# A change to a kernel

A Trainium2 kernel in Tile. Each change is traced through the code before it is run; then its result is given, and at the end why.

## The inputs

From the reference program:

~~~python
D_MODEL = 1024
BATCH = 1
SEQ = 1024
DEPTH = 2
GRID_W = 64
CTX_LEN = 256
N_EVEN = (DEPTH + 1) // 2
N_ODD = DEPTH // 2
D_FF = 4 * D_MODEL
N_MOD = 6
EPS = 1e-6
F32 = jnp.float32
MLA_HEADS = 8
MLA_NOPE = 64
MLA_ROPE = 32
MLA_V = 64
MLA_QK = MLA_NOPE + MLA_ROPE
MLA_Q_RANK = 3 * D_MODEL // 8
MLA_KV_RANK = D_MODEL // 4
ROPE_THETA = 10000.0
Q_BLOCK = 128
GLA_HEADS = 4
GLA_DK = 64
GLA_DV = 128
GLA_GATE_RANK = 16
GLA_GATE_NORM = 16.0
GLA_CHUNK = 64
GDN_HEADS = 8
GDN_DK = 64
GDN_DV = 128
GDN_CONV = 3
GDN_CHUNK = 64
EVEN_SPLITS = (MLA_Q_RANK, MLA_KV_RANK, MLA_ROPE,
               GLA_HEADS * GLA_DK, GLA_HEADS * GLA_DK, GLA_HEADS * GLA_DV, GLA_HEADS * GLA_DV,
               2 * GLA_GATE_RANK)
EVEN_IN = 2240
MIX_WIDTH = MLA_HEADS * MLA_V + GLA_HEADS * GLA_DV
GDN_QKV = 2 * GDN_HEADS * GDN_DK + GDN_HEADS * GDN_DV
ODD_SPLITS = (GDN_QKV, GDN_HEADS * GDN_DV, 2 * GDN_HEADS, 2 * GDN_HEADS)
ODD_IN = 3104
GDN_WIDTH = GDN_HEADS * GDN_DV
def setup_inputs(seed: int = 0) -> dict:
    key = jax.random.key(seed)
    ks = iter(jax.random.split(key, 40))
    nrm = lambda shape, scale: jax.random.normal(next(ks), shape, F32) * scale
    gain = lambda shape: 1.0 + 0.05 * jax.random.normal(next(ks), shape, F32)
    d = D_MODEL
    dt = jnp.exp(jax.random.uniform(next(ks), (N_ODD, 2, GDN_HEADS), F32, np.log(1e-3), np.log(1e-1)))
    return {
        "x": nrm((BATCH, SEQ, d), 1.0),
        "c": nrm((BATCH, d), 1.0),
        "ctx": nrm((BATCH, CTX_LEN, d), 1.0),
        "c_ctx": nrm((d,), 1.0),
        "ada_w": nrm((DEPTH, d, N_MOD * d), 0.5 * d ** -0.5),
        "ada_b": nrm((DEPTH, N_MOD * d), 0.02),
        "norm1_w": gain((DEPTH, d)),
        "norm2_w": gain((DEPTH, d)),
        "mlp_w1": nrm((DEPTH, d, D_FF), d ** -0.5),
        "mlp_w2": nrm((DEPTH, D_FF, d), D_FF ** -0.5),
        "even_w_in": nrm((N_EVEN, d, EVEN_IN), d ** -0.5),
        "mla_q_norm": gain((N_EVEN, MLA_Q_RANK)),
        "mla_w_uq": nrm((N_EVEN, MLA_Q_RANK, MLA_HEADS * MLA_QK), MLA_Q_RANK ** -0.5),
        "mla_kv_norm": gain((N_EVEN, MLA_KV_RANK)),
        "mla_w_ukv": nrm((N_EVEN, MLA_KV_RANK, MLA_HEADS * (MLA_NOPE + MLA_V)), MLA_KV_RANK ** -0.5),
        "gla_gate_up": nrm((N_EVEN, 2, GLA_GATE_RANK, GLA_HEADS * GLA_DK), GLA_GATE_RANK ** -0.5),
        "gla_gate_bias": nrm((N_EVEN, 2, GLA_HEADS * GLA_DK), 0.1),
        "gla_o_norm": gain((N_EVEN, GLA_DV)),
        "even_w_out": nrm((N_EVEN, MIX_WIDTH, d), MIX_WIDTH ** -0.5),
        "gdn_w_in": nrm((N_ODD, d, ODD_IN), d ** -0.5),
        "gdn_conv_w": nrm((N_ODD, GDN_CONV, GDN_QKV), GDN_CONV ** -0.5),
        "gdn_a_log": jnp.log(jax.random.uniform(next(ks), (N_ODD, 2, GDN_HEADS), F32, 1.0, 16.0)),
        "gdn_dt_bias": dt + jnp.log(-jnp.expm1(-dt)),
        "gdn_o_norm": gain((N_ODD, GDN_DV)),
        "gdn_w_out": nrm((N_ODD, GDN_WIDTH, d), GDN_WIDTH ** -0.5),
        "final_norm": gain((d,)),
    }
def setup_inputs(seed=0):
    import zlib
    import numpy as np
    out = dict(_drawn_inputs(seed))
    spreads = {}
    factors = {'ctx': 2.806,
     'c_ctx': 2.895,
     'mla_q_norm': 8.0,
     'mla_w_uq': 3.226,
     'mla_kv_norm': 8.0,
     'gla_gate_bias': 8.0,
     'gla_o_norm': 7.385,
     'gdn_o_norm': 27.253,
     'norm2_w': 3.581}
    for name, (base, spread) in spreads.items():
        noise = np.random.default_rng([zlib.crc32(name.encode()), seed]).standard_normal(out[name].shape)
        drawn = base * np.exp(spread * noise) if base else spread * noise
        out[name] = jnp.asarray(drawn.astype(out[name].dtype))
    for name, factor in factors.items():
        out[name] = (out[name] * factor).astype(out[name].dtype)
    return out
~~~

## The kernel

This version passes the check below. Parts that the changes do not touch are left out, as marked.

~~~python
from contextlib import ExitStack
import numpy as np
import concourse.bass as bass
import concourse.tile as tile
from concourse import mybir
from concourse._compat import with_exitstack
F32 = mybir.dt.float32
F32R = mybir.dt.float32r
I32 = mybir.dt.int32
AF = mybir.ActivationFunctionType
ALU = mybir.AluOpType
AX = mybir.AxisListType
PSUM = bass.MemoryType.PSUM
DRAM = bass.MemoryType.DRAM
D = 1024
KD = D // 128
LAT = 1024
CTX = 256
T = LAT + CTX
NT = T // 128
# ... lines 21 to 24 left out
BLOCKS = [(0, 512), (512, 512), (1024, 256)]
# ... lines 26 to 28 left out
def hybrid_backbone(ctx: ExitStack, tc: tile.TileContext, a, out, taps=None):
    nc = tc.nc
    taps = taps or {}
    V, S, G, PE = nc.vector, nc.scalar, nc.gpsimd, nc.tensor
    def pool(stack, name, bufs=1, **kw):
        return stack.enter_context(tc.tile_pool(name=name, bufs=bufs, reuse_waits="tile", **kw))
# ... lines 35 to 42 left out
    def after(ins, prev):
        if prev is not None:
            tc.add_manual_dep(ins.ins, prev.ins.name,
                              mybir.DependencyInfo(mybir.DependencyClass.NoSync, mybir.DependencyReason.DATA), reason="order")
        return ins
# ... lines 48 to 73 left out
    def lane(gen, weight=1.0, front=False):
        lanes.insert(0 if front else len(lanes), (gen, weight))
        return gen
    cc = const.tile([128, KD, 2], F32, name="cc")
    nc.sync.dma_start(out=cc, in_=a["cc"])
    ident = const.tile([128, 128], F32, name="ident")
# ... lines 80 to 87 left out
    S.activation(out=sc, in_=cc, func=AF.Silu)
# ... lines 89 to 92 left out
    def ada_lane(l, mods, cols, wpool, accpool, ppool, ptag, wait=1):
        nj = cols // 128
        for m in mods:
            for u in range(m * D // cols, (m + 1) * D // cols):
# ... lines 97 to 106 left out
                for _ in range(wait):
                    yield None
                pt = ppool.tile([128, nj, 2], F32, name="adat", tag=ptag)
                for j in range(nj):
                    for c in range(2):
                        PE.matmul(pt[:, j, c:c + 1], acc[c][:, j * 128:(j + 1) * 128], ones, start=True, stop=True)
                us = slice(u * nj, (u + 1) * nj)
                V.tensor_tensor(out=mod[l][:, us, :], in0=pt, in1=adab[:, l, us].unsqueeze(2).to_broadcast([128, nj, 2]), op=ALU.add)
# ... lines 115 to 117 left out
    def ada_first(m, half, wpool, ypool, ppool):
        u = 2 * m + half
        py = ppool.tile([128, 512], F32, name="py", tag="q")
# ... lines 121 to 125 left out
        V.tensor_copy(out=y[:2], in_=py[:2])
        pt = ppool.tile([128, 4, 2], F32, name="adat", tag="q")
        for j in range(4):
            PE.matmul(pt[:, j, :], y[:2, j * 128:(j + 1) * 128], ident[:2, :2], start=True, stop=True)
        us = slice(u * 4, u * 4 + 4)
        V.tensor_tensor(out=mod[0][:, us, :], in0=pt, in1=adab[:, 0, us].unsqueeze(2).to_broadcast([128, 4, 2]), op=ALU.add)
        if m == 1:
            ada_scales(0, 0, slice(4 * half, 4 * half + 4))
    def ada_scales(l, which, ks=slice(0, KD)):
# ... lines 135 to 138 left out
    def split(src, hi, lo, lo_eng, hi_scale=None):
        if hi_scale is None:
            S.copy(out=hi, in_=src)
# ... lines 142 to 144 left out
    def load_w(src, wp, n=1024, wbufs=None, eng=None, sp=None):
        st = (sp or wp).tile([128, n], F32, name="wst", tag="wst", **({"bufs": wbufs} if wbufs else {}))
# ... lines 147 to 151 left out
    def mm3(ps, hi_w, lo_w, hi_x, lo_x, first, last):
        PE.matmul(ps, hi_w, hi_x, start=first, stop=False)
        PE.matmul(ps, hi_w, lo_x, start=False, stop=False)
        PE.matmul(ps, lo_w, hi_x, start=False, stop=last)
# ... lines 156 to 165 left out
    def rsqrt_small(p, ssq, n, dim, gain=1.0):
        m, m2, t, y = (p.tile([128, n], F32, name=x, tag=x) for x in ("rs_m", "rs_m2", "rs_t", "rs_y"))
        s0 = p.tile([128, n], I32, name="rs_s", tag="rs_s")
        g2 = gain * gain
        V.tensor_scalar(out=m, in0=ssq, scalar1=-0.5 / (dim * g2), scalar2=-0.5 * EPS / g2, op0=ALU.mult, op1=ALU.add)
        V.tensor_scalar(out=s0, in0=m.bitcast(I32), scalar1=-0.5, scalar2=1597463007.0 - 2.0 ** 22 - 2.0 ** 30, op0=ALU.mult, op1=ALU.add)
        V.tensor_scalar(out=m2, in0=m, scalar1=3.375, scalar2=None, op0=ALU.mult)
        r = s0.bitcast(F32)
        V.tensor_tensor(out=t, in0=r, in1=r, op=ALU.mult)
        V.tensor_tensor(out=t, in0=t, in1=m, op=ALU.mult)
        V.scalar_tensor_tensor(out=t, in0=t, scalar=5.0 / 3.0, in1=t, op0=ALU.add, op1=ALU.mult)
        V.scalar_tensor_tensor(out=y, in0=t, scalar=1.25, in1=r, op0=ALU.add, op1=ALU.mult)
        V.tensor_tensor(out=t, in0=y, in1=y, op=ALU.mult)
        V.tensor_tensor(out=t, in0=t, in1=m2, op=ALU.mult)
        V.scalar_tensor_tensor(out=y, in0=t, scalar=2.25, in1=y, op0=ALU.add, op1=ALU.mult)
        return y
    def rsqrt_pool(p, ssq, n, dim):
        m, t, u, y = (p.tile([128, n], F32, name=x, tag=x) for x in ("rp_m", "rp_t", "rp_u", "rp_y"))
        s0 = p.tile([128, n], I32, name="rp_s", tag="rp_s")
        G.tensor_scalar(out=m, in0=ssq, scalar1=-0.5 / dim, scalar2=-0.5 * EPS, op0=ALU.mult, op1=ALU.add)
        G.tensor_scalar(out=s0, in0=m.bitcast(I32), scalar1=-0.5, scalar2=1597463007.0 - 2.0 ** 22 - 2.0 ** 30, op0=ALU.mult, op1=ALU.add)
        r = s0.bitcast(F32)
        for _ in range(3):
# ... lines 189 to 194 left out
    def stat_lane(hs, c0, n, tp, small, pp, ptag, dim, inc=False, engs=(V, G)):
        acc = []
        for i, h in enumerate(hs):
            sq = tp.tile([128, 512], F32, name="sq", tag="t")
            S.activation(out=sq[:, :n], in_=h[:, c0:c0 + n], func=AF.Square)
            if len(acc) < (1 if inc else 2) or (inc and i == len(hs) - 1):
                acc.append(sq)
# ... lines 202 to 205 left out
        for _ in range(2 if inc else 1):
# ... lines 207 to 209 left out
        last = None
        for t in range(nt):
            for i, x in enumerate(acc):
                last = after(PE.matmul(st[:, t:t + 1], x[:, t * 128:(t + 1) * 128], ones, start=(i == 0), stop=(i == len(acc) - 1)), last)
        r = rsqrt_small(small, st[:, :nt], nt, dim)
        yield 1.2
        return r
    def spread(r, nt, pp, ptag):
        rb = pp.tile([128, 512], F32, name="rb", tag=ptag)
        for t in range(nt):
            PE.matmul(rb[:, t * 128:(t + 1) * 128], r[:, t:t + 1].to_broadcast([128, 128]), ident, start=True, stop=True)
# ... lines 221 to 224 left out
    def norm_lane(hs, c0, n, A, B, dst, tp, small, pp, ptag, r=None, inc=False, rb=None, ks=range(KD)):
        c = 0 if c0 < LAT else 1
        if r is None and rb is None:
            r = yield from stat_lane(hs, c0, n, tp, small, pp, ptag, D, inc)
# ... lines 229 to 232 left out
        for k in ks:
            hi, lo = dst(k)
            t1 = tp.tile([128, 512], F32, name="nt1", tag="t")
            V.scalar_tensor_tensor(out=t1[:, :n], in0=hs[k][:, c0:c0 + n], scalar=A[:, k, c:c + 1], in1=rb[:, :n],
# ... lines 237 to 245 left out
    class Act:
        def __init__(self):
            self.t = {}
        def add(self, p, nm, blocks):
            for c0, n in blocks:
                self.t[c0] = (n, [p.tile([128, n], F32R, name=f"{nm}h{c0}_{k}") for k in range(KD)],
                              [p.tile([128, n], F32R, name=f"{nm}l{c0}_{k}") for k in range(KD)])
        def at(self, k, c0, n):
# ... lines 254 to 257 left out
    d_gs = [dram.tile([128, T], F32, name=f"d_gs{i}") for i in range(4)]
# ... lines 259 to 263 left out
    d_mix = [dram.tile([128, T], F32, name=f"d_mix{i}") for i in range(KD)]
# ... lines 265 to 267 left out
    keep = pool(e0, "keep", side="right")
    small_t = keep.tile([128, T], F32, name="small_t")
    cq = [keep.tile([128, T], F32, name=f"cq{i}") for i in range(3)]
    ckv = [keep.tile([128, T], F32, name=f"ckv{i}") for i in range(2)]
    ksm = pool(e0, "ksm", side="right")
    lssq = ksm.tile([128, 2, NT], F32, name="lssq")
    mn_w = const.tile([128, 5], F32, name="mn_w")
    nc.sync.dma_start(out=mn_w, in_=a["mla_nw"])
    gst = ExitStack()
    ADAW = 1.3
    gla = {}
    def gla_gates(g):
        for h in range(4):
            while h and ("kn", h - 1) not in gla:
                yield None
            ab = g.sb.tile([128, T], F32, name="gab")
            mn = g.sb.tile([128, T], F32, name="gmn")
            for (c0, n) in BLOCKS:
# ... lines 286 to 296 left out
            for z in range(2):
                p0 = slice(64 * z, 64 * z + 64)
                st = -1 if z else 1
                V.tensor_tensor_scan(out=b[p0, ::st], data0=g.cm[p0], data1=mn[p0, ::st],
                                     initial=0.0, op0=ALU.mult, op1=ALU.add)
                yield 1.4
            E_ = mn
            S.activation(out=E_, in_=b, func=AF.Exp, scale=1.0 / 16.0)
            S.activation(out=b, in_=b, func=AF.Exp, scale=-1.0 / 16.0)
            yield None
            while h and ("out", h - 1) not in gla:
                yield None
# ... lines 309 to 323 stand in the diff
                pt = g.pp.tile([128, 4, 128], F32, name="pt", tag="p")
                for i in range(m):
# ... lines 326 to 332 stand in the diff
        k = g.sb.tile([128, T], F32, name="gk")
        for z in range(2):
            nc.sync.dma_start(out=q[64 * z:64 * z + 64], in_=d_gq[h // 2][r0:r0 + 64, :])
            nc.sync.dma_start(out=k[64 * z:64 * z + 64], in_=d_gk[h // 2][r0:r0 + 64, :])
        v = g.sb.tile([128, NT, 128], F32, name="gvt")
# ... lines 338 to 432 stand in the diff
        g = Gla()
        gc = pool(gst, "gc", side="right")
        g.sb = pool(gst, "g1", side="right")
        g.sm = pool(gst, "gsm", 2, side="right")
        g.pp = pool(gst, "gpp", 3, space=PSUM, side="right")
        g.gu = gc.tile([128, 4, 128], F32, name="gu")
        nc.sync.dma_start(out=g.gu[64:96], in_=a["gu"])
        g.gb = gc.tile([128, 4], F32, name="gb")
        nc.sync.dma_start(out=g.gb, in_=a["gb"])
        g.on = gc.tile([128, 1], F32, name="gon")
        nc.sync.dma_start(out=g.on, in_=a["gla_on"])
        g.cm = gc.tile([128, T], F32, name="cm")
        G.memset(g.cm, 1.0)
        G.memset(g.cm[:, 0::64], 0.0)
        g.mk = gc.tile([128, 2, 128], F32, name="mk")
        nc.sync.dma_start(out=g.mk, in_=a["gmask"])
        gla_load(g, 0)
        lane(gla_gates(g), 2.0)
        lane(gla_main(g), 2.0)
    with ExitStack() as e1:
        ap_ = pool(e1, "a0")
        a0 = Act()
        a0.add(ap_, "a0", BLOCKS)
        wp = pool(e1, "w0", 2)
        pp = pool(e1, "pp1", 5, space=PSUM)
        def dense0(chunks, blocks, rate=0.6, every=1e9, between=None, ws=None):
            ws = ws or [load_w(a["ewT"][m], wp) for m, _ in chunks]
            for b, (c0, n) in enumerate(blocks):
                for w, (_, dst) in zip(ws, chunks):
                    ps = pp.tile([128, 512], F32, name="ps", tag="p")
                    group(ps, n, KD, lambda k: colk(w, k), lambda k: a0.at(k, c0, n), rate, every)
                    dst(c0, n, ps)
                if between:
                    between(b)
        evp = pool(e1, "evd", 2)
        def to_dram(dst, func=None):
            def f(c0, n, ps):
                t = evp.tile([128, 512], F32, name="evt", tag="evt")
# ... lines 471 to 476 left out
        def to_sb(dst):
            return lambda c0, n, ps: S.copy(out=dst[:, c0:c0 + n], in_=ps[:, :n])
        with ExitStack() as e2:
            xp = pool(e2, "x0")
            tmp = pool(e2, "tmp0", 5)
            small = pool(e2, "sm0", 2)
            xs = [xp.tile([128, T], F32, name=f"x{k}") for k in range(KD)]
            def load_x(b):
                c0, n = BLOCKS[b]
                for k in range(KD):
                    nc.sync.dma_start(out=xs[k][:, c0:c0 + n], in_=a["xT"][k * 128:(k + 1) * 128, c0:c0 + n])
            def norm0(b, **kw):
                c0, n = BLOCKS[b]
                return norm_lane(xs, c0, n, A1[0], mod[0][:, 0:8, :], lambda k: a0.at(k, c0, n), tmp, small, pp, "p", **kw)
            c0, n = BLOCKS[0]
            first = [(0, to_sb(small_t)), (1, to_dram(d_gq[0])), (3, to_dram(d_gk[0]))]
            pq = pool(e2, "ppq", 3, space=PSUM)
# ... lines 494 to 501 left out
            pss = [pp.tile([128, 512], F32, name="ps", tag="p") for _ in range(2)]
            for half in range(2):
# ... lines 504 to 510 left out
                for k in range(4 * half, 4 * half + 4):
                    for w, ps in zip(ws0, pss):
                        mm3(ps[:, :n], *colk(w, k), *a0.at(k, c0, n), k == 0, k == KD - 1)
            e3.close()
            wx = pool(e2, "wx", 1)
            ws0.append(load_w(a["ewT"][3], wx))
            for (_, dst), ps in zip(first, pss):
                dst(c0, n, ps)
            nl = lane(norm0(1, r=r1))
            dense0(first[2:], BLOCKS[:1], 0.8, 1.6, None, ws0[2:])
            complete(nl)
            lane(norm0(2))
            dense0(first, BLOCKS[1:2], 0.8, 1.6, None, ws0)
            drain()
            dense0(first, BLOCKS[2:], 0.8, 1.6, None, ws0)
        with ExitStack() as e2:
            aw = pool(e2, "aw1", 5, side="right")
            ac = pool(e2, "ac1", 2, side="right")
            ada = lane(ada_lane(0, (2, 3, 4), 512, aw, ac, pp, "p", 2), ADAW)
            wn = pool(e2, "wn0", 1)
            def dense_N(dst):
                his, los = [], []
                for q in range(4):
# ... lines 534 to 538 left out
                    his.append(hi)
                    los.append(lo)
                for t in range(NT):
                    ps = pp.tile([128, 512], F32, name="ps", tag="p")
                    for k in range(KD):
                        hx, lx = a0.at(k, t * 128, 128)
# ... lines 545 to 550 left out
            dense0([(2, to_dram(d_gq[1]))], BLOCKS, 0.9)
            dense0([(4, to_dram(d_gk[1]))], BLOCKS, 0.9)
            def gv_out(t, ps):
                v = evp.tile([128, 512], F32, name="evt", tag="evt")
                S.copy(out=v, in_=ps)
# ... lines 556 to 559 left out
        def lat_stat(j, i, c0, n, sq):
            yield None
            t0, nt = c0 // 128, n // 128
# ... lines 563 to 565 left out
            dst = lssq[:, j, t0:t0 + nt]
# ... lines 567 to 571 left out
        def latent_lane(j, hs, w0, dim):
            yield None
            r = rsqrt_small(ksm, lssq[:, j], NT, dim)
            yield 1.5
            yield None
            for (c0, n) in BLOCKS:
                rb = pp.tile([128, 512], F32, name="ps", tag="p")
                for t in range(n // 128):
                    PE.matmul(rb[:, t * 128:(t + 1) * 128], r[:, c0 // 128 + t:c0 // 128 + t + 1].to_broadcast([128, 128]), ident,
                              start=True, stop=True)
                for i, x in enumerate(hs):
# ... lines 583 to 585 left out
        def latent(j, i, hs):
            def f(c0, n, ps):
                S.copy(out=hs[i][:, c0:c0 + n], in_=ps[:, :n])
                sq = evp.tile([128, 512], F32, name="evt", tag="evt")
                S.activation(out=sq[:, :n], in_=ps[:, :n], func=AF.Square)
                lane(lat_stat(j, i, c0, n, sq), front=True)
            dense0([((5, 8)[j] + i, f)], BLOCKS, 0.8, 1.6)
            if i == len(hs) - 1:
                pump(0.1)
                pump(0.1)
                lane(latent_lane(j, hs, (0, 3)[j], (384, 256)[j]))
# ... lines 597 to 609 stand in the diff
                nc.sync.dma_start(out=taps[nm][i], in_=dd[i])
    el = ExitStack()
    hip = pool(el, "hip")
    cqh = [hip.tile([128, T], F32R, name=f"cqh{i}") for i in range(3)]
    ckh = [hip.tile([128, T], F32R, name=f"ckh{i}") for i in range(2)]
    cql = [hip.tile([128, T], F32R, name=f"cql{i}") for i in range(3)]
    ckl = [hip.tile([128, T], F32R, name=f"ckl{i}") for i in range(2)]
    wp = pool(el, "wa", 2)
    def proj(m, nm, kt, xh, xl, w, pp, tag):
        hi, lo = w
        for (c0, n) in BLOCKS:
            ps = pp.tile([128, 512], F32, name="S", tag=tag)
            for k in range(kt):
                mm3(ps[:, :n], hi[:, k * 128:(k + 1) * 128], lo[:, k * 128:(k + 1) * 128],
                    xh[k][:, c0:c0 + n], xl[k][:, c0:c0 + n], k == 0, k == kt - 1)
            yield c0, n, ps[:, :n]
    with ExitStack() as e2:
        rp = pool(e2, "rope")
        cosT = rp.tile([128, LAT], F32, name="cosT")
        sinT = rp.tile([128, LAT], F32, name="sinT")
        nc.scalar.dma_start(out=cosT, in_=a["cosT"])
        nc.scalar.dma_start(out=sinT, in_=a["sinT"])
        tmp = pool(e2, "tmpq", 2)
        pp = pool(e2, "ppq", 5, space=PSUM)
        wv = [load_w(a["ukvv"][:, k * 512:(k + 1) * 512], wp, 512) for k in range(2)]
        for hs, hh, hl in ((ckv, ckh, ckl), (cq, cqh, cql)):
            for (c0, n) in BLOCKS:
                for i, x in enumerate(hs):
                    split(x[:, c0:c0 + n], hh[i][:, c0:c0 + n], hl[i][:, c0:c0 + n], (V, G)[i % 2])
        for (c0, n) in BLOCKS:
            cs = slice(c0, c0 + n)
            kp, k2 = (tmp.tile([32, 512], F32, name=x, bufs=1)[:, :n] for x in ("kp", "k2"))
            if c0 < LAT:
                V.tensor_tensor(out=kp, in0=small_t[0:32, cs], in1=cosT[0:32, cs], op=ALU.mult)
                V.tensor_tensor(out=k2, in0=small_t[32:64, cs], in1=sinT[32:64, cs], op=ALU.mult)
                G.tensor_tensor(out=kp, in0=kp, in1=k2, op=ALU.add)
            else:
                G.tensor_copy(out=kp, in_=small_t[0:32, cs])
            kph, kpl = (tmp.tile([32, 512], F32R, name=x, bufs=1)[:, :n] for x in ("kph", "kpl"))
            split(kp, kph, kpl, G)
            G.dma_start(out=d_kp[0][:, cs], in_=kph)
            G.dma_start(out=d_kp[1][:, cs], in_=kpl)
        for t in range(NT):
            ps = pp.tile([128, 512], F32, name="pv", tag="p")
            x0 = slice(t * 128, (t + 1) * 128)
# ... lines 655 to 660 left out
            S.copy(out=vo, in_=ps)
            nc.sync.dma_start(out=d_v[t * 128:(t + 1) * 128, :], in_=vo)
            pump(1.3)
        for g in range(2):
            wpe = [load_w(a["uq"][4 + g + 2 * i], wp, 384, eng=V) for i in range(2)]
            for (c0, n, p1), (_, _, p2) in zip(*(proj(0, "uq", 3, cqh, cql, w, pp, "p") for w in wpe)):
# ... lines 667 to 674 left out
                else:
                    S.copy(out=pef[:, :n], in_=p1)
# ... lines 677 to 683 left out
    gst.close()
    e0.close()
    ea = ExitStack()
    at = pool(ea, "at", side="right")
    Kh = [at.tile([97, T], F32R, name=f"Kh{i}") for i in range(3)]
    Kl = [at.tile([97, T], F32R, name=f"Kl{i}") for i in range(3)]
    Qh = [[at.tile([97, n], F32R, name=f"Qh{i}_{c0}") for c0, n in BLOCKS] for i in range(3)]
    Ql = [[at.tile([97, n], F32R, name=f"Ql{i}_{c0}") for c0, n in BLOCKS] for i in range(3)]
    Vh = [at.tile([128, NT, 128], F32R, name=f"Vh{i}") for i in range(3)]
    Vl = [at.tile([128, NT, 64], F32R, name=f"Vl{i}") for i in range(3)]
    identr = at.tile([128, 128], F32R, name="identr")
    S.copy(out=identr, in_=ident)
    for i in range(3):
        S.copy(out=Kh[i][96:97, :], in_=ident[96:97, 96:97].to_broadcast([1, T]))
        S.activation(out=Kl[i][96:97, :], in_=ident[96:97, 96:97].to_broadcast([1, T]), func=AF.Copy, scale=0.0)
        for q in Ql[i]:
            S.activation(out=q[96:97, :], in_=ident[96:97, 96:97].to_broadcast([1, q.shape[1]]), func=AF.Copy, scale=0.0)
        V.tensor_copy(out=Vh[i][:, :, 64:128], in_=ones.unsqueeze(1).to_broadcast([128, NT, 64]))
        G.dma_start(out=Kh[i][64:96, :], in_=d_kp[0])
        G.dma_start(out=Kl[i][64:96, :], in_=d_kp[1])
# ... lines 704 to 707 left out
    def stage_pools():
        apool = pool(act1_stack, "actA")
        mix.add(apool, "mx", BLOCKS[:1])
        wm[0] = pool(act1_stack, "wm", 3)
        lp[0] = pool(elp, "lo0", 3)
    def prep0(k, b, eng):
        c0, n = BLOCKS[b]
        x = lp[0].tile([128, 512], F32, name="mx_in")
        nc.sync.dma_start(out=x[:, :n], in_=d_mix[k][:, c0:c0 + n])
        if k < 4:
            r = lp[0].tile([128, 512], F32, name="mx_r", bufs=lp[1])
# ... lines 719 to 721 left out
        split(x[:, :n], *mix.at(k, c0, n), eng)
    with ExitStack() as e2:
        vp = pool(e2, "vp", 1, side="right")
        Pp = pool(e2, "Pp", 6, side="right")
        op_ = pool(e2, "op", 2, side="right")
        small = pool(e2, "sma", 4, side="right")
        ppS = pool(e2, "ppS", 5, space=PSUM)
        ppA = pool(e2, "ppA", 2, space=PSUM)
        ppR = pool(e2, "ppR", 1, space=PSUM)
        def pair_ops(m):
            sl = [(2 * m + i) % 3 for i in range(2)]
            wk, wq = load_w(a["ukvk"][m], wp, 256, eng=G if m else V), load_w(a["uq"][m], wp, 384, eng=G if m else V)
            vf = vp.tile([128, NT, 128], F32, name="vf")
# ... lines 735 to 754 left out
        def max_ops(hd, b):
            c0, n = BLOCKS[b]
            kb = BLOCKS if b < 2 else BLOCKS[2:]
# ... lines 758 to 769 left out
            for qt in range(n // 128):
                PE.matmul(pr[:, qt * 128:(qt + 1) * 128], mr[:, qt:qt + 1].to_broadcast([128, 128]), identr, start=True, stop=True)
            S.activation(out=qh[96:97, :], in_=pr[96:97, :n], func=AF.Copy, scale=-1.0)
            yield
        def pv(st):
            hd, b, j, last, ph, pl = st
            c0, n = BLOCKS[b]
# ... lines 777 to 780 left out
            PE.matmul(o[:, :n], vh[:, j, :], ph[:, :n], start=(j == (0 if b < 2 else NTL)), stop=False, skip_group_check=True)
            PE.matmul(o[0:64, :n], vl[:, j, :], ph[:, :n], start=False, stop=False, skip_group_check=True)
            PE.matmul(o[:, :n], vh[:, j, :], pl[:, :n], start=False, stop=last, skip_group_check=True)
            if last:
                ot = op_.tile([65, 512], F32, name="ot")
                S.copy(out=ot[:, :n], in_=o[0:65, :n])
                r0 = 64 * (hd % 2)
                nc.sync.dma_start(out=d_sum[hd:hd + 1, c0:c0 + n], in_=ot[64:65, :n])
                nc.sync.dma_start(out=d_mix[hd // 2][r0:r0 + 64, c0:c0 + n], in_=ot[0:64, :n])
                if hd % 2:
                    rcps.append(rcp_ops(hd // 2, c0, n))
        def rcp_ops(m, c0, n):
            w = n // 64
            sm = small.tile([128, 8], F32, name="sm")
            for i in range(2):
                nc.sync.dma_start(out=sm[64 * i:64 * i + 64, :w], in_=d_sum[2 * m + i, c0:c0 + n].rearrange("(q w) -> q w", w=w))
            for _ in range(3):
                yield
            sq = small.tile([128, 8], F32, name="sq")
            V.reciprocal(out=sq[:, :w], in_=sm[:, :w])
# ... lines 801 to 805 left out
        for hd in range(8):
            for b in range(3):
                ks = range(NT) if b < 2 else range(NTL, NT)
                steps += [(hd, b, j, j == NT - 1) for j in ks]
# ... lines 810 to 813 left out
        for _ in jobs:
            next(pj, None)
        jobs = []
        for hd, b, j, last in steps:
# ... lines 818 to 821 left out
            c0, n = BLOCKS[b]
            ps = ppS.tile([128, 512], F32, name="S", tag="S")
            ko = slice(j * 128, (j + 1) * 128)
# ... lines 825 to 829 left out
            if j % 2:
                S.copy(out=ph[:, :n], in_=P_[:, :n])
# ... lines 832 to 844 left out
            for x in list(rcps):
                if next(x, 1):
                    rcps.remove(x)
            if (hd, b, j) == (7, 2, NT - 1):
                prep0(3, 0, G)
            for _ in range(2):
                if jobs and next(jobs[0], 1):
                    jobs.pop(0)
            pend.append((hd, b, j, last, ph, pl))
# ... lines 854 to 866 left out
    def out_proj(l, wname, passes, mix, prep, base, act, add, stack, wp, w, span, sp=None):
# ... lines 868 to 870 left out
        pp = pool(stack, "ppo", 3, space=PSUM)
# ... lines 872 to 874 left out
        for i, blks in enumerate(passes):
            stats = []
            todo = list(prep[i + 1]) if i + 1 < len(passes) else []
            cs = slice(blks[0][0], blks[-1][0] + blks[-1][1])
# ... lines 879 to 908 left out
    def mlp(l, blocks, tail_blocks, act, lanes_in, tail, wp, then=None):
        groups = [2] * 16 if then else [2] * 14 + [1, 3]
        ntok = blocks[-1][0] + blocks[-1][1]
        with ExitStack() as e1:
# ... lines 913 to 940 left out
            done = 0
            for g, ng in enumerate(groups):
                last = g == len(groups) - 1
# ... lines 944 to 1016 left out
    with ExitStack() as e1:
        pp = pool(e1, "pp1d", 4, space=PSUM)
# ... lines 1019 to 1027 left out
        with ExitStack() as e2:
# ... lines 1029 to 1064 left out
            def qk_lane(y, nt, gain, m, key):
                yield None
                nat = cv.tile([128, NT, 128], F32, name="nat", tag="nat")
                ssq = small.tile([128, NT, 2], F32, name="ssq")
                for t0 in range(0, nt, 4):
                    n = min(4, nt - t0)
                    pt = ptp.tile([128, 4, 128], F32, name="pt", tag="t")
# ... lines 1072 to 1088 left out
                for t0 in range(0, nt, 4):
                    n = min(4, nt - t0)
                    pt = ptp.tile([128, 4, 128], F32, name="pt", tag="t")
# ... lines 1092 to 1096 left out
            def v_lane(y, hh):
                yield None
                vn = cv.tile([128, NT, 128], F32, name="vn", tag="nat")
                for t0 in range(0, NT, 4):
                    n = min(4, NT - t0)
                    pt = ptp.tile([128, 4, 128], F32, name="pt", tag="t")
# ... lines 1103 to 1124 left out
            beta, nbeta, gcum, eg, bek, ge, neg = (gate_tile(x) for x in ("beta", "nbeta", "gcum", "eg", "bek", "ge", "neg"))
# ... lines 1126 to 1128 left out
            for c0 in range(0, NC, 10):
# ... lines 1130 to 1133 left out
                for hp_ in range(2):
                    rr = slice(64 * hp_, 64 * hp_ + 64)
# ... lines 1136 to 1172 left out
            def decay_lane():
                for s, m in enumerate(sets):
# ... lines 1175 to 1177 left out
                    for z in range(2):
# ... lines 1179 to 1185 left out
                        for i in range(2):
                            pG = ptp.tile([128, 8, 64], F32, name="pG", tag="t")
                            PE.matmul(pG, tri[:, 2, :], R[:, 8 * i:8 * i + 8].rearrange("p h f -> p (h f)"), start=True, stop=True)
                            if m < 4:
                                gi = g_[:, 8 * i:8 * i + 8].unsqueeze(2).to_broadcast([128, 8, 64])
                                V.tensor_tensor(out=Nm[:, z, 8 * i:8 * i + 8], in0=pG, in1=gi, op=ALU.subtract)
                            else:
                                gi = g_[:, 2 * i:2 * i + 2].unsqueeze(3).to_broadcast([128, 2, 4, 64])
# ... lines 1194 to 1217 left out
            def inv_lane():
                for m in sets:
# ... lines 1220 to 1222 left out
                    def prod(j, dst):
                        for i in range(2):
                            pk = ptp.tile([128, 8, 64], F32, name="pk", tag="t")
                            for c in range(8):
                                for hp_ in range(2):
                                    rr = slice(64 * hp_, 64 * hp_ + 64)
# ... lines 1229 to 1327 left out
        def window(name, n, i, engs):
            w = wpools[i].tile([128, 4, n, 128], F32, name=name)
            for hp_ in range(2):
                rr, cc_ = slice(64 * hp_, 64 * hp_ + 64), slice(64 - 64 * hp_, 128 - 64 * hp_)
# ... lines 1332 to 1341 left out
        def load_x(n=99):
            while xorder and xfree and n:
# ... lines 1344 to 1346 left out
                cs = slice(4 * w, 4 * w + 4)
                for hp_ in range(2):
                    rr = slice(64 * hp_, 64 * hp_ + 64)
# ... lines 1350 to 1353 left out
        def load_y(m, z, w):
# ... lines 1355 to 1357 left out
            cs = slice(4 * w, 4 * w + 4)
            k = slice(0, 2) if w < 4 else 0
            for hp_ in range(2):
                rr = slice(64 * hp_, 64 * hp_ + 64)
# ... lines 1362 to 1397 left out
    def prep1(m, g, gl, ptp):
        p0 = (512, 0, 256, 768)[g]
# ... lines 1400 to 1403 left out
        pt = ptp.tile([128, 4, 128], F32, name="pt", tag="pt")
# ... lines 1405 to 1418 left out
    with ExitStack() as e1:
# ... lines 1420 to 1425 left out
        xfree.extend(xwindow(1, j, (G, G)) for j in range(2))
# ... lines 1427 to 1429 left out
        def scan_round(items, prev):
            pa = [ps_.tile([128, 3, 128], F32, name="pa", tag="pa") for _ in items]
# ... lines 1432 to 1476 left out
                        V.scalar_tensor_tensor(out=S2, in0=it["S"], scalar=ge[it["s1"]], in1=pS[it["i"]], op0=ALU.mult, op1=ALU.add)
# ... lines 1478 to 1577 left out
def prep(inputs):
# ... lines 1579 to 1594 left out
    cq, ckv, kpe, gq, gk, gv, gg, gl = (w[:, o[i]:o[i + 1]] for i in range(8))
# ... lines 1596 to 1609 left out
    row = np.repeat(np.arange(16, dtype=f), 64)
# ... lines 1611 to 1613 left out
    cs = np.repeat(np.cos(ang)[:, :, None, :], 2, 2).reshape(LAT, 32)
# ... lines 1615 to 1627 left out
    sm = np.concatenate([w[:, 3072:3104], np.zeros((D, 96), f)], 1)
# ... lines 1629 to 1651 left out
~~~

## The check

Each version is built for the chip and then run in the instruction-level simulator with its race detector on. The run must end, and the outputs must be finite and agree with the reference within bounds. A version can fail by a data race, a semaphore race, a deadlock, NaN or inf, wrong values, a read of memory that it has not written, or a refusal by the build. The simulator fills memory that was never written with NaN and refuses most reads of bytes that still belong to an earlier tile. Tile gives a tile its slot at its first write; tiles of one tag take their slots in the order in which the code first writes them, while other ready work may be reordered; a deadlock over slots is found when the kernel is built.

## Change 1, to the kernel above

~~~diff
--- before.py
+++ after.py
@@ -309,15 +309,18 @@
             ge = g.sm.tile([128, 20], F32, name="gge")
             V.tensor_copy(out=ge[0:64], in_=E_[0:64, 63::64])
             V.tensor_copy(out=ge[64:128], in_=E_[64:128, 0::64])
+            gi = g.sm.tile([128, 20], F32, name="ggi")
+            V.tensor_copy(out=gi[0:64, 0:4], in_=ge[0:64, 16:20])
+            V.tensor_copy(out=gi[0:64, 4:20], in_=ge[0:64, 0:16])
+            V.tensor_copy(out=gi[64:128], in_=ge[64:128, ::-1])
             q, k, v = gla["load", h]
             V.scalar_tensor_tensor(out=q, in0=q, scalar=0.125, in1=E_, op0=ALU.mult, op1=ALU.mult)
             V.tensor_tensor(out=k, in0=k, in1=b, op=ALU.mult)
+            gla["qk", h] = True
             yield 3.0
             V.tensor_tensor(out=b.rearrange("p (c i) -> p c i", i=64), in0=k.rearrange("p (c i) -> p c i", i=64),
                             in1=ge.unsqueeze(2).to_broadcast([128, 20, 64]), op=ALU.mult)
             yield 1.4
-            while h and ("done", h - 1) not in gla:
-                yield None
             kn = g.sb.tile([128, NT, 128], F32, name="gkn", tag="gkn")
             for t0 in (0, 4, 8):
                 m = min(4, NT - t0)
@@ -326,7 +329,7 @@
                     PE.transpose(pt[:, i, :], b[:, (t0 + i) * 128:(t0 + i + 1) * 128], ident)
                 S.copy(out=kn[:, t0:t0 + m, :], in_=pt[:, :m, :])
                 yield 0.6
-            gla["kn", h] = (ge, kn)
+            gla["kn", h] = (gi, kn)
     def gla_load(g, h):
         r0 = 64 * (h % 2)
         q = g.sb.tile([128, T], F32, name="gq")
@@ -338,95 +341,93 @@
         nc.sync.dma_start(out=v, in_=d_gv[:, h * 128:(h + 1) * 128].rearrange("(t p) d -> p t d", p=128))
         gla["load", h] = (q, k, v)
     def gla_main(g):
-        f_order = list(range(16, 20)) + list(range(16))
-        b_order = list(range(19, 15, -1)) + list(range(15, -1, -1))
+        od = [list(range(16, 20)) + list(range(16)), list(range(19, -1, -1))]
+        step = [[o.index(c) for c in range(20)] for o in od]
         for h in range(4):
+            while ("qk", h) not in gla:
+                yield None
+            qd, ki, v = gla["load", h]
+            A_ = g.sb.tile([128, NT, 128], F32, name="gA")
+            for t0 in (0, 4, 8):
+                m = min(4, NT - t0)
+                tb = g.sb.tile([128, 4, 128], F32, name="gtb", tag="gtb", bufs=3)
+                pa = [g.pp.tile([128, 4, 128], F32, name="pa", tag="p") for _ in range(2)]
+                for i in range(m):
+                    for z in range(2):
+                        tt = slice((t0 + i) * 128, (t0 + i + 1) * 128)
+                        PE.matmul(pa[z][:, i, :], ki[64 * z:64 * z + 64, tt], qd[64 * z:64 * z + 64, tt], start=True, stop=True)
+                for z in range(2):
+                    V.tensor_tensor(out=tb[:, :m] if z else A_[:, t0:t0 + m, :], in0=pa[z][:, :m, :],
+                                    in1=g.mk[:, z:z + 1, :].to_broadcast([128, m, 128]), op=ALU.mult)
+                G.tensor_tensor(out=A_[:, t0:t0 + m, :], in0=A_[:, t0:t0 + m, :], in1=tb[:, :m], op=ALU.add)
+                yield 1.4
             while ("kn", h) not in gla:
                 yield None
-            ge, kn = gla["kn", h]
-            qd, ki, v = gla["load", h]
+            gi, kn = gla["kn", h]
             stt = g.sb.tile([128, 20, 128], F32, name="gst")
-            G.memset(stt[0:64, f_order[0], :], 0.0)
-            G.memset(stt[64:128, b_order[0], :], 0.0)
-            for t0 in (0, 4, 8):
-                m = min(4, NT - t0)
-                for z in range(2):
-                    pk = g.pp.tile([128, 4, 128], F32, name="pk", tag="p")
-                    for i in range(m):
-                        PE.matmul(pk[:, i, :], kn[64 * z:64 * z + 64, t0 + i, :], v[64 * z:64 * z + 64, t0 + i, :], start=True, stop=True)
-                    for p0, od in ((0, f_order), (64, b_order)):
-                        runs = []
-                        for i in range(m):
-                            at = od.index(2 * (t0 + i) + z)
-                            if at < 19:
-                                if runs and od[at + 1] == runs[-1][1][-1] + 2:
-                                    runs[-1][1].append(od[at + 1])
-                                else:
-                                    runs.append((i, [od[at + 1]]))
-                        for i, cs in runs:
-                            S.copy(out=stt[p0:p0 + 64, cs[0]:cs[-1] + 1:2, :], in_=pk[p0:p0 + 64, i:i + len(cs), :])
-                    yield 0.9
-            A_ = g.sb.tile([128, NT, 128], F32, name="gA")
-            def scores(t0):
-                m = min(4, NT - t0)
-                tb = g.sb.tile([128, 4, 128], F32, name="gtb", bufs=2)
-                for z in range(2):
-                    pa = g.pp.tile([128, 4, 128], F32, name="pa", tag="p")
-                    for i in range(m):
-                        tt = slice((t0 + i) * 128, (t0 + i + 1) * 128)
-                        PE.matmul(pa[:, i, :], ki[64 * z:64 * z + 64, tt], qd[64 * z:64 * z + 64, tt], start=True, stop=True)
-                    V.tensor_tensor(out=tb[:, :m] if z else A_[:, t0:t0 + m, :], in0=pa[:, :m, :],
-                                    in1=g.mk[:, z:z + 1, :].to_broadcast([128, m, 128]), op=ALU.mult)
-                G.tensor_tensor(out=A_[:, t0:t0 + m, :], in0=A_[:, t0:t0 + m, :], in1=tb[:, :m], op=ALU.add)
-            yield None
-            for i in range(19):
-                for p0, od in ((0, f_order), (64, b_order)):
-                    c, c2 = od[i], od[i + 1]
-                    if i:
-                        V.scalar_tensor_tensor(out=stt[p0:p0 + 64, c2, :], in0=stt[p0:p0 + 64, c, :], scalar=ge[p0:p0 + 64, c:c + 1],
-                                               in1=stt[p0:p0 + 64, c2, :], op0=ALU.mult, op1=ALU.add)
-                yield 0.4
-                if i % 6 == 3 and i < 16:
-                    scores(4 * (i // 6))
-                    yield 1.1
-            o = kn
+            G.memset(stt[:, 0, :], 0.0)
+            for s0 in (0, 8, 16):
+                pk = [g.pp.tile([128, 4, 128], F32, name="pk", tag="p") for _ in range(2)]
+                n = min(8, 19 - s0)
+                for i in range(n):
+                    for d in range(2):
+                        t, z = divmod(od[d][s0 + i], 2)
+                        PE.matmul(pk[i % 2][64 * d:64 * d + 64, i // 2, :], kn[64 * z:64 * z + 64, t, 64 * d:64 * d + 64],
+                                  v[64 * z:64 * z + 64, t, :], start=True, stop=True, tile_position=(64 * z, 64 * d))
+                for i in range(n):
+                    s = s0 + i
+                    V.scalar_tensor_tensor(out=stt[:, s + 1, :], in0=stt[:, s, :], scalar=gi[:, s:s + 1], in1=pk[i % 2][:, i // 2, :],
+                                           op0=ALU.mult, op1=ALU.add)
+                    if i % 4 == 3:
+                        yield 1.4
+            while h and ("done", h - 1) not in gla:
+                yield None
+            o = g.sb.tile([128, NT, 128], F32, name="go")
             ssq = g.sm.tile([128, NT], F32, name="gssq")
             yield None
-            for t0 in (0, 4, 8):
+            for t0 in (8, 0, 4):
                 m = min(4, NT - t0)
                 po = g.pp.tile([128, 4, 128], F32, name="po", tag="p")
                 last = None
+                def states(d):
+                    nonlocal last
+                    rr = slice(64 * d, 64 * d + 64)
+                    for i in range(m):
+                        for z in range(2):
+                            c = 2 * (t0 + i) + z
+                            last = after(PE.matmul(po[64 * z:64 * z + 64, i, :], qd[rr, c * 64:(c + 1) * 64], stt[rr, step[d][c], :],
+                                                   start=d == 0, stop=False, tile_position=(64 * d, 64 * z), skip_group_check=True), last)
+                states(0)
                 for i in range(m):
-                    t = t0 + i
-                    for z in range(2):
-                        c = 2 * t + z
-                        last = after(PE.matmul(po[64 * z:64 * z + 64, i, :], qd[:, c * 64:(c + 1) * 64], stt[:, c, :], start=True,
-                                               stop=False, tile_position=(0, 64 * z), skip_group_check=True), last)
-                    last = after(PE.matmul(po[:, i, :], A_[:, t, :], v[:, t, :], start=False, stop=True, skip_group_check=True), last)
+                    last = after(PE.matmul(po[:, i, :], A_[:, t0 + i, :], v[:, t0 + i, :], start=False, stop=False, skip_group_check=True), last)
+                states(1)
                 S.copy(out=o[:, t0:t0 + m, :], in_=po[:, :m, :])
-                tb = g.sb.tile([128, 4, 128], F32, name="gtb", bufs=2)
+                tb = g.sb.tile([128, 4, 128], F32, name="gtb", tag="gtb", bufs=3)
                 G.tensor_tensor(out=tb[:, :m], in0=o[:, t0:t0 + m, :], in1=o[:, t0:t0 + m, :], op=ALU.mult)
                 V.tensor_reduce(out=ssq[:, t0:t0 + m], in_=tb[:, :m], axis=AX.X, op=ALU.add)
                 yield 1.2
             gla["out", h] = True
             if h < 3:
                 gla_load(g, h + 1)
-            r = rsqrt_small(g.sm, ssq, NT, 128)
-            V.tensor_tensor(out=o, in0=o, in1=r.unsqueeze(2).to_broadcast([128, NT, 128]), op=ALU.mult)
-            yield 2.8
+            lane(gla_tail(g, h, o, ssq), 2.0)
+            yield 0.1
+    def gla_tail(g, h, o, ssq):
+        r = rsqrt_small(g.sm, ssq, NT, 128)
+        V.tensor_tensor(out=o, in0=o, in1=r.unsqueeze(2).to_broadcast([128, NT, 128]), op=ALU.mult)
+        yield 2.8
+        yield None
+        while ("gs", h) not in gla:
             yield None
-            while ("gs", h) not in gla:
-                yield None
-            for (c0, n) in BLOCKS:
-                gs = g.sb.tile([128, 512], F32, name="gs", bufs=2)
-                nc.sync.dma_start(out=gs[:, :n], in_=d_gs[h][:, c0:c0 + n])
-                pt = g.pp.tile([128, 512], F32, name="pt", tag="p")
-                for i in range(n // 128):
-                    PE.transpose(pt[:, i * 128:(i + 1) * 128], o[:, c0 // 128 + i, :], ident)
-                V.scalar_tensor_tensor(out=gs[:, :n], in0=pt[:, :n], scalar=g.on, in1=gs[:, :n], op0=ALU.mult, op1=ALU.mult)
-                nc.sync.dma_start(out=d_mix[4 + h][:, c0:c0 + n], in_=gs[:, :n])
-                yield 0.7
-            gla["done", h] = True
+        for (c0, n) in BLOCKS:
+            gs = g.sb.tile([128, 512], F32, name="gs", tag="gtb", bufs=3)
+            nc.sync.dma_start(out=gs[:, :n], in_=d_gs[h][:, c0:c0 + n])
+            pt = g.pp.tile([128, 512], F32, name="pt", tag="p")
+            for i in range(n // 128):
+                PE.transpose(pt[:, i * 128:(i + 1) * 128], o[:, c0 // 128 + i, :], ident)
+            V.scalar_tensor_tensor(out=gs[:, :n], in0=pt[:, :n], scalar=g.on, in1=gs[:, :n], op0=ALU.mult, op1=ALU.mult)
+            nc.sync.dma_start(out=d_mix[4 + h][:, c0:c0 + n], in_=gs[:, :n])
+            yield 0.7
+        gla["done", h] = True
     class Gla:
         pass
     def gla_start():
@@ -597,13 +598,8 @@
         for i in range(4):
             dense0([(10 + i, to_dram(d_gs[i], AF.Silu))], BLOCKS, 0.8, 1.6)
             gla["gs", i] = True
-            if i == 0:
-                latent(1, 0, ckv)
-                latent(1, 1, ckv)
-                latent(0, 0, cq)
-            if i == 1:
-                latent(0, 1, cq)
-                latent(0, 2, cq)
+            for j, c, hs in (((1, 0, ckv),), ((1, 1, ckv),), ((0, 0, cq), (0, 1, cq), (0, 2, cq)), ())[i]:
+                latent(j, c, hs)
     if "gq" in taps:
         for nm, dd in (("gq", d_gq), ("gk", d_gk)):
             for i in range(2):
~~~

### Trace

1. The diff, in order.
 - `gla_gates`: new `gi` tile "ggi" [128, 20] in `g.sm`, with three copies from `ge`. New key `("qk", h)`. The wait on `("done", h - 1)` before `kn` is removed. `gla["kn", h]` now carries `gi`.
 - `gla_main`: `od`/`step` tables. Scores move first, with two `pa` banks and tag "gtb" at bufs=3. `stt` becomes step-indexed, memset at slot 0, and filled from two `pk` banks by one V instruction per step.
 - Outputs: new tile "go" in place of `o = kn`. `po` is filled as `states(0)`, then the `A_` products, then `states(1)`.
 - `gla_tail`: norm and store become a separate lane; `gs` joins tag "gtb".
 - The `latent` calls are spread over the `i` loop.

2. Decays in `gi`. Forward order is 16..19, 0..15, so step s must use `ge[:, 16+s]` for s<4 and `ge[:, s-4]` after that. `gi[0:64, 0:4]` from `ge[0:64, 16:20]` and `gi[0:64, 4:20]` from `ge[0:64, 0:16]` give that. Backward order is 19-s, and `ge[64:128, ::-1]` gives `ge[19-s]`. All 20 columns are written on both halves before `gla["kn", h]` is set. Values agree.

3. Does the removed wait let `kn(h)` land on live data? `gkn` has one slot. Previously `o = kn` lived until the store, hence the `done` wait. Now `kn(h-1)` is read last by the `pk` matmuls, which are traced before `gla["out", h-1] = True`, and `gla_gates` still has `while h and ("out", h - 1) not in gla` earlier in its body. The slot release therefore depends only on accessors already traced. Closed by that line.

4. Scores. `pa[z]` takes `ki[64z:...]` against `qd[64z:...]`, so each bank is written from one row half only, all with start=True and stop=True. Those groups are finished in one matmul, so clearing bits of neighbours does nothing. The z=0 product lands in `A_`, z=1 in `tb`, and G adds them in SBUF. For t0=8, m=2, and only `:m` is read. Data `qd`, `ki` exist because `qk` is set after both V operations. Sound.

5. State products. Pass s0=0: n=8, with step i in `pk[i % 2]`, column block `i // 2` (0..3). Forward c=16+i has z=i%2 for i<4, and c=i-4 keeps the same parity; backward c=19-i has z=1-i%2. Hence `pk[0]` receives forward from rows 0-63 in columns 0-63, and backward from rows 64-127 in columns 64-127. Question: is this a row-tile collision? The Trainium skill's PSUM page says that different row tiles must not write one bank at once, while the collision it measured was in one bank × quadrant. Here the two row tiles keep to partitions 0-63 and 64-127, so no quadrant sees two row tiles. Pass s0=8 keeps the parity; s0=16 has n=3, steps 16 to 18, writing `stt` slots 17 to 19. The broader bank statement leaves a small residual doubt, not a demonstrated conflict.

6. Recurrence: `stt[s+1] = stt[s]*gi[s] + pk`, starting from `G.memset(stt[:, 0, :], 0.0)`. One PSUM input plus SBUF operands is legal on V. At s=0 the state is zero, so the result is the product. Slots 0..19 are all written. `step[d][c]` is the position of c, so the state read for chunk c is the one before c is added, as before. Values agree.

7. Slots of tag "p" (three). `pk` holds two across one mid-pass yield (i=3). Another lane's `pt` takes the third and is freed by its own S or V reader, whichever lane asks next. No circular wait appears from a free pool. "gtb": each `tb` or `gs` has its reader traced right after it. `go` is protected by `while h and ("done", h - 1)`, and `gla_tail` needs only `gs` keys, which the dense loop sets without waiting on GLA. How a lane appended during pumping is visited is in left-out lines. SBUF growth is about 5 KiB for `go` less 2 KiB from gtb/gs; the total cannot be formed.

8. The output bank. `po` is [128, 4, 128] F32: 4·128·4 = 2048 bytes, exactly one bank. `states(0)` runs i=0..m-1, z=0..1, with `start=d == 0`, that is start=True for every (i, z). The Trainium skill (PSUM page) states that a first matmul clears the written bits over the whole 2 KiB bank on the quadrants it writes, leaving data alone, and that a later matmul without the flag overwrites where the bit is clear.
 With t0=0, m=4:
 - (i=0, z=0): clears partitions 0-63, all 512 columns; writes and sets columns 0-127.
 - (i=0, z=1): the same on partitions 64-127.
 - (i=1, z=0): clears partitions 0-63 again, so the bits of columns 0-127 go to 0; sets 128-255.
 - (i=2) and (i=3) continue likewise.
 After `states(0)` only columns 384-511 have their bits set, on all 128 partitions.

9. Next, `PE.matmul(po[:, i, :], A_[:, t0 + i, :], v[:, t0 + i, :], start=False, ...)`. For i=0, 1, 2 the bits are clear, so the product overwrites the forward-state contribution and sets the bits. For i=3 it adds. `states(1)` with start=False then adds everywhere. Result: for t0=0 and t0=4, three of four tiles lack the forward inter-chunk term; for t0=8 (m=2), tile 8 lacks it and tile 9 keeps it.

10. Question: did the old order suffer likewise? It issued z=0, z=1 and then the `A_` matmul inside the same `i`, so block i was complete before block i+1 cleared bits. The new order opens four groups in one bank × quadrant before closing any. The `after` chain fixes precisely this sequence, so scheduling cannot rescue it. `skip_group_check=True` is on these calls, so no group check is asked for.

11. Is the lost term visible? Tile 8 holds c=16, 17, forward steps 0 and 1: c=16 has the zero state, but c=17 does not. Tiles 0-2 and 4-6 hold c=0..5 and 8..13, whose forward state has gathered the context chunks and the preceding latents. The lost values are finite, then normalised by `rsqrt_small` and scaled by `g.on`, whose gain is drawn with factor 7.385; they go to `d_mix[4 + h]` and into the mixer output for all four heads. The deviation is large and holds no NaN, since every column of `po` read by `S.copy` was written.

12. The `latent` move: i=0 does (1,0), i=1 does (1,1), i=2 does the three `cq`. All five calls still occur, in the original order, so each `i == len(hs) - 1` still follows its predecessors. Harmless.

13. Weighing. The clearing of forward-state bits in `po` is certain on every schedule and yields finite wrong values. The row-tile sharing of `pk` is only a doubt, kept to separate quadrants. Forecast: the run ends, and outputs differ from the reference.

Verdict before the run: it gives wrong values (chance of passing: 8 in 100).

### Result

The version failed with a data race.

~~~text
PsumBankConflict: PSUM bank conflict (core 0): PE WRITE(po_1971) and the earlier PE WRITE(po_1971) both use PSUM bank 6, partitions 0-31, and nothing orders them: the earlier instruction is PE instruction #927 and engine PE is only synchronized with PE instructions through #916. PSUM collision: two Tensor Engine matmuls from different row tiles (stationary operands at SBUF partitions 0 and 64, tiling mode 64x64) write the same PSUM bank quadrant (partitions 0-63 and 0-63) without ordering. The PE array runs different row tiles of one tiling mode concurrently; on trn2 this is NRT error 1004 (PSUM_COLLISION) at 4 or more fp32 columns per matmul and silently wrong sums at 1-2 columns.
Prior Instruction I-1974 :  PE Matmult out=[dt.float32@po_1971_set+128:[[512, 64], [1, 128]]] in=[dt.float32@gst_1842_set+256:[[2560, 64], [1, 128]], dt.float32@gq_1682_set+1152:[[1280, 64], [1, 64]]] start_tensor_calc=True stop_tensor_calc=False tile_size=(64, 64) tile_position=(0, 0) 
Current Instruction I-1978 :  PE Matmult out=[dt.float32@po_1971_set:[[512, 64], [1, 128]]] in=[dt.float32@gst_1842_set+164224:[[2560, 64], [1, 128]], dt.float32@gq_1682_set+82944:[[1280, 64], [1, 64]]] start_tensor_calc=False stop_tensor_calc=False tile_size=(64, 64) tile_position=(64, 0) 
~~~

## Trying a fix

Both named writes go to one `po` bank. At `t0 = 8`, `m` is 2. `states(0)` writes column offset 128 (`i = 1`, `z = 0`) from stationary rows 0-63; after two `A_` products, `states(1)` writes offset 0 from rows 64-127. Both reach partitions 0-63. PE is synchronized only through #916, short of #927; `after` adds only a NoSync edge. The added split of the state product by `d` into one `po` set this off. Its `start=d == 0` also clears earlier column blocks before `A_` arrives, as steps 8 and 9 found. A repair must keep the two row tiles in separate banks and finish each block before the next start. Two `po` tiles, summed on evacuation, do so while keeping step-indexed `stt`. `pa` already separates banks, `pk` quadrants.

~~~diff
--- before.py
+++ after.py
@@ -388,19 +388,16 @@
             for t0 in (8, 0, 4):
                 m = min(4, NT - t0)
-                po = g.pp.tile([128, 4, 128], F32, name="po", tag="p")
+                po = [g.pp.tile([128, 4, 128], F32, name="po", tag="p") for _ in range(2)]
                 last = None
-                def states(d):
-                    nonlocal last
-                    rr = slice(64 * d, 64 * d + 64)
-                    for i in range(m):
+                for i in range(m):
+                    for d in range(2):
+                        rr = slice(64 * d, 64 * d + 64)
                         for z in range(2):
                             c = 2 * (t0 + i) + z
-                            last = after(PE.matmul(po[64 * z:64 * z + 64, i, :], qd[rr, c * 64:(c + 1) * 64], stt[rr, step[d][c], :],
-                                                   start=d == 0, stop=False, tile_position=(64 * d, 64 * z), skip_group_check=True), last)
-                states(0)
-                for i in range(m):
-                    last = after(PE.matmul(po[:, i, :], A_[:, t0 + i, :], v[:, t0 + i, :], start=False, stop=False, skip_group_check=True), last)
-                states(1)
-                S.copy(out=o[:, t0:t0 + m, :], in_=po[:, :m, :])
+                            last = after(PE.matmul(po[d][64 * z:64 * z + 64, i, :], qd[rr, c * 64:(c + 1) * 64], stt[rr, step[d][c], :],
+                                                   start=True, stop=d == 1, tile_position=(64 * d, 64 * z), skip_group_check=True), last)
+                    last = after(PE.matmul(po[0][:, i, :], A_[:, t0 + i, :], v[:, t0 + i, :], start=False, stop=True, skip_group_check=True), last)
+                S.copy(out=o[:, t0:t0 + m, :], in_=po[0][:, :m, :])
+                V.tensor_tensor(out=o[:, t0:t0 + m, :], in0=o[:, t0:t0 + m, :], in1=po[1][:, :m, :], op=ALU.add)
                 tb = g.sb.tile([128, 4, 128], F32, name="gtb", tag="gtb", bufs=3)
                 G.tensor_tensor(out=tb[:, :m], in0=o[:, t0:t0 + m, :], in1=o[:, t0:t0 + m, :], op=ALU.mult)
~~~

Row tile 0 now writes only `po[0]` and row tile 64 only `po[1]`. In `po[0]` the `A_` product lands before the next block's start clears bits, so no partial sum is lost. The pair takes two of the three slots of tag "p", but its writes and readers are traced without a yield between them, so a slot deadlock is unlikely. What remains is a later fault that the early stop hid, or the mixed tile sizes in `po[0]`. Chance of passing: 83 in 100.

The patched version passed the check.

The run confirms that the patched version passes the simulator; it was not run on a chip. The patch cures the collision, but one edit also mends the bit clearing, so neither half is proven alone. "A repair must" is too strong: a real wait between the row tiles, and a start only at each half's first block, would serve too. The patch gives up the single-bank sum, for a second "p" slot and a V add.

## Why change 1 failed

Different row tiles of one mode may not write one bank × quadrant concurrently: the message and the Trainium skill's PUSM page, "PSUM — Partial Sum Buffer", both say so. Before the change one matmul contracted all 128 rows of a state product into `po`, so no second row tile wrote it. The page calls such an overlap harmful on trn2. No run on a chip tested whether the two full-array `A_` products would keep this pair apart.

The trace in hindsight. Step 5 put the row-tile question to `pk` and closed it on separate quadrants; steps 8 to 10 never put it to `po`. Step 10 says "The `after` chain fixes precisely this sequence" and stops at issue order. Step 13 therefore kept "only a doubt" about `pk` and wrongly forecast that the run ends.

The bit-clearing fault of steps 8 to 11 is real by the PSUM page's rule, but the failing run stopped before any comparison, so its wrong values were never seen. The patched version lacks it: in `po[0]` each block's `A_` product comes before the next block's start, and the groups in `po[1]` are single matmuls.

To carry over. When a matmul's contraction is split into row tiles, by operands that start at different partitions, with `tile_position` given as for `po` or without it as for `pa`, list for every PSUM bank × quadrant which row tiles write it. Two different ones of one tiling mode need separate banks, separate quadrants, a real wait or an explicit drain; a NoSync order on PE is not such a wait.
